# A change to a kernel

A Trainium2 kernel in raw Bass. Each change is traced through the code before it is run; then its result is given, and at the end why.

## The inputs

From the reference program:

~~~python
D_MODEL = 1024
BATCH = 1
SEQ = 1024
DEPTH = 1
HEAD_DIM = 64
D_A = D_MODEL // 4
D_B = 3 * D_MODEL // 8
D_C = 3 * D_MODEL // 8
D_MIX = D_A + D_B + D_C
N_HEADS_A = D_A // HEAD_DIM
N_BLOCKS_B = D_B // HEAD_DIM
N_HEADS_C = D_C // HEAD_DIM
CHUNK = 128
CONV_B = 4
LRU_C = 8.0
LORA_W = 64
LORA_A = 64
LORA_G = 128
D_FF = 2816
CONV_FF = 3
N_MOD = 6
EPS = 1e-6
LN_EPS = 1e-5
GN_EPS = 64e-5
P_A = 2 * D_A
P_B = 2 * D_B
P_C = 3 * D_C + LORA_W + LORA_A + LORA_G
P_IN = P_A + P_B + P_C
_first_inputs = first_inputs
_narrow_inputs = first_inputs
CHUNK_2 = 64
D_MIX_2 = D_MODEL
S5_WIDTH = D_MIX_2 // 2
S5_GROUP = 16
S5_GROUPS = S5_WIDTH // S5_GROUP
S5_STATE = 64
S5_DT_MIN = 0.001
S5_DT_MAX = 0.1
RET_WIDTH = D_MIX_2 - S5_WIDTH
RET_HEADS = 4
RET_DV = RET_WIDTH // RET_HEADS
RET_DK = RET_DV // 2
D_IN = S5_WIDTH + 2 * RET_HEADS * RET_DK + 2 * RET_WIDTH
CONV_W = 3
ROPE_BASE = 10000.0
DEEPNORM_ALPHA = (2.0 * DEPTH) ** 0.25
DEEPNORM_BETA = (8.0 * DEPTH) ** -0.25
def setup_inputs(seed=0):
    out = dict(first_inputs(seed))
    for name, value in second_inputs(seed + 1).items():
        if name != "x":
            out[name + "_2"] = value
    return out
def setup_inputs(seed=0):
    import zlib
    import numpy as np
    out = dict(_drawn_inputs(seed))
    spreads = {}
    factors = {'rwkv_k_k': 2.694, 's5_lambda_re_2': 3.237, 's5_glu_b_2': 8.0, 's5_out_gain_2': 4.303}
    for name, (base, spread) in spreads.items():
        noise = np.random.default_rng([zlib.crc32(name.encode()), seed]).standard_normal(out[name].shape)
        drawn = base * np.exp(spread * noise) if base else spread * noise
        out[name] = __import__('jax').numpy.asarray(drawn.astype(out[name].dtype))
    for name, factor in factors.items():
        out[name] = (out[name] * factor).astype(out[name].dtype)
    return out
~~~

## The kernel

This version passes the check below. Parts that the changes do not touch are left out, as marked.

~~~python
from contextlib import ExitStack
import numpy as np
import concourse.bass as bass
from concourse import mybir
F32 = mybir.dt.float32
BF16 = mybir.dt.bfloat16
F32R = mybir.dt.float32r
I32 = mybir.dt.int32
ALU = mybir.AluOpType
ACT = mybir.ActivationFunctionType
P = 128
D = 1024
S = 1024
# ... lines 14 to 22 left out
CH = 128
NC = S // CH
S5_T = 8
S5_G = 32
S5_N = S // S5_T
# ... lines 28 to 43 left out
for _name, _n in [("ident", 128), ("ones", 128), ("block_ones", 128), ("block_mean", 128), ("causal", 128),
# ... lines 45 to 51 left out
def shape_constants():
    c = np.zeros((P, NCONST), np.float32)
    def put(name, a):
        at, n = CONST[name]
# ... lines 56 to 58 left out
    put("ident", r == k)
# ... lines 60 to 63 left out
    m1 = (r64 % 2 == 1) & (k64 == r64 - 1)
    m1t = (r64 % 2 == 0) & (k64 == r64 + 1)
# ... lines 66 to 70 left out
    heads = np.arange(4, dtype=np.float64)
    lg = np.log1p(-(2.0 ** (-5.0 - heads)))
    same = (r // 64) == (k // 64)
    decay = (np.concatenate([np.where(same, np.exp(np.abs(r - k) * g), 0.0) * 64.0 ** -0.5 for g in lg], 1))
    tcol = np.arange(P)
    xi = np.concatenate([np.exp(((tcol % 64)[None, :] + 1.0) * lg[2 * i + tcol // 64][:, None]) for i in range(2)], 1)
    ret = np.concatenate([decay, xi], 1).astype(np.float32)
    put("ret_zeta", np.stack([np.where(tcol // 64 == j, np.exp((63.0 - (tcol % 64)) * x) * 64.0 ** -0.5, 0.0)
                              for j in range(2) for x in lg], 1))
    put("head0", (r < 64))
    put("head1", (r >= 64))
# ... lines 82 to 88 stand in the diff
    cos, sin = np.cos(ang), np.sin(ang)
    rope = np.stack([np.concatenate([cos] * 4, 0), np.concatenate([-sin, sin] * 2, 0)], 1).astype(np.float32)
    n_row = np.broadcast_to(np.arange(S5_N, dtype=np.float32), (P, S5_N)).copy()
    return {"const": c, "keep": keep, "ret": ret, "rope": rope, "n_row": n_row}
def build(nc, a):
    with ExitStack() as ctx:
        sems, counts = {}, {}
        def E(name):
            if name not in sems:
                sems[name] = ctx.enter_context(nc.semaphore(name))
            return sems[name]
        def sb(name, shape, dt=F32):
            return ctx.enter_context(nc.sbuf_tensor(name, shape, dt))
        with nc.sbuf_tensor("work", [P, 47, S], F32) as W:
            pass
        HR0 = sb("rounded_0_7", [P, 8, S], F32R)
        HR = sb("rhs_rounded", [P, 8, S], F32R)
        HH = sb("hidden_rounded", [P, 11, S], F32R)
        M27 = sb("slots_27_41", [P, 15, S])
        WR = sb("weights_rounded", [P, 3, S], F32R)
        M45 = sb("slots_45_46", [P, 2, S])
        slot_47 = sb("slot_47", [P, S])
        par = sb("par", [P, NVEC])
# ... lines 112 to 118 stand in the diff
        lru_w = W[:, LRUW, 0:768].rearrange("p (g i n) -> p g i n", g=2, i=3)
        PT = [ctx.enter_context(nc.psum_tensor(f"pt{i}", [P, S], F32)) for i in range(4)]
        def w(slot):
            if slot >= 48:
                return EX[:, slot - 48, :]
            return W[:, slot, :] if slot < 47 else slot_47[:, :]
        def col(name, i=0, n=1):
            return par[:, COL[name] + i:COL[name] + i + n]
        def const(name):
            at, n = CONST[name]
            return cst[:, at:at + n]
        def small(at, n=1):
            return sm[:, at:at + n]
        def bank(b):
            return PT[b // 2][:, (b % 2) * 512:(b % 2) * 512 + 512]
# ... lines 134 to 137 left out
        RR, KK, VV, XWA, XG = 21, 24, 27, 30, 31
        Z, B, GG, BV = 0, 3, (6, 7, 32), (33, 34, 37)
# ... lines 140 to 142 left out
        CA, CB_, CC, CD = (8, 9, 10), (11, 12, 13), (14, 15, 38), (39, 40, 41)
# ... lines 144 to 154 left out
        def pt(name):
            return PT[place[name] % 4]
# ... lines 157 to 168 left out
        BESIDE = (("c1", "c4", "c7"), ("c2", "c5", "c8"), ("o0", "o1", "o2"))
        for i in range(3):
            first, second, third = BESIDE[i]
# ... lines 172 to 174 left out
            use(first, "dve")
            use(f"kks{i}", "dve")
            use(f"kkb{i}", "dve")
            use(second, "dve")
            use(f"bon{i}", "dve")
            use(third, "dve")
        for step, later in (("gm", (3,)), ("gv", (4, 5)), ("gb", (6, 7))):
            for i in range(3):
                use(f"{step}{i}", "dve")
# ... lines 184 to 190 left out
        S5_STEPS = {"A": (("br", "act"), ("brs", "act"), ("tp", "dve")), "B": (("xs", "dve"), ("xx", "dve")), "C": (("yy", "act"),)}
        ORDER2 = ["u0", "u1", "u2", "u3", "q0", "q1", ("swap", 0), ("A", 0), ("B", 0), "k0", ("swap", 1), ("C", 0), "k1",
                  ("swap", 2), ("A", 1), ("B", 1), "V0", ("swap", 3), ("C", 1), "g0", ("A", 2), ("B", 2), "V1", ("C", 2), "g1",
                  ("A", 3), ("B", 3), "g2", ("C", 3), "g3"]
# ... lines 195 to 203 left out
        job2 = {nm: n for n, (nm, _) in enumerate(JOBS2)}
# ... lines 205 to 231 left out
        def did(eng, ins, name):
            counts[name] = counts.get(name, 0) + 1
            ins.then_inc(E(name), 1)
            eng.wait_ge(E(name), counts[name])
            return counts[name]
# ... lines 237 to 248 left out
        job1 = {nm: n for n, (nm, _) in enumerate(JOBS1)}
# ... lines 250 to 253 left out
        def p1_lo(n):
            return M45[:, :, :].rearrange("p a n -> p (a n)").bitcast(BF16)[:, (n % 3) * S:(n % 3) * S + S]
# ... lines 256 to 259 left out
        def lo(slot, i):
            return w(slot + i // 2).bitcast(BF16)[:, (i % 2) * S:(i % 2) * S + S]
# ... lines 262 to 278 left out
        def row_sums(pe, name, src, counts):
            claim(pe, name)
            for k, s in enumerate(src):
                pe.wait_ge(E("squares"), counts[k])
                for h in range(2):
                    ins = pe.matmul(pt(name)[0:1, h * 512:h * 512 + 512], const("ones")[:, 0:1],
                                    w(s)[:, h * 512:h * 512 + 512], start=(k == 0), stop=(k == 7), skip_group_check=True)
            ins.then_inc(E("pt_filled"), 1)
        def row_kept(act, name):
            filled(act, name)
            emptied(act, act.activation(w(ROW)[0:1, :], pt(name)[0:1, :], ACT.Copy), name, "act")
        def row_columns(pe, name, row):
            claim(pe, name)
            pe.wait_ge(E("pt_emptied_act"), ordinal[row])
            for st in range(8):
                ins = pe.matmul(pt(name)[:, st:st + 1], w(ROW)[0:1, st * P:(st + 1) * P], const("ones")[0:1, 0:1],
                                start=True, stop=True, skip_group_check=True)
            ins.then_inc(E("pt_filled"), 1)
        def token_rows(pe, name, ready, rows):
            claim(pe, name)
            pe.wait_ge(E(ready[0]), ready[1])
            for st in range(8):
                ins = pe.matmul(pt(name)[:, st * P:(st + 1) * P], rows(st), const("ident"), start=True, stop=True,
                                skip_group_check=True)
            ins.then_inc(E("pt_filled"), 1)
        def one_row(st):
            return small(RS + st).to_broadcast([P, P])
        def head_rows(pe, name, ready, at):
            claim(pe, name)
            pe.wait_ge(E(ready[0]), ready[1])
            for st in range(8):
                for h in range(2):
                    ins = pe.matmul(pt(name)[h * HD:(h + 1) * HD, st * P:(st + 1) * P],
                                    small(at + 2 * st + h).to_broadcast([P, HD]), const("ident"), start=True, stop=True,
# ... lines 313 to 327 left out
        def linear(pe, name, weights, rhs_slots, wait=None, ready=None):
# ... lines 329 to 332 left out
            for h in range(2):
                for k, s in enumerate(rhs_slots):
# ... lines 335 to 338 left out
            ins.then_inc(E("pt_filled"), 1)
        def bank_a(i):
            return PT[i][:, 0:512]
        def bank_b(i):
            return PT[i][:, 512:1024]
        def half(n):
            return slice(64 * n, 64 * n + 64)
# ... lines 346 to 368 stand in the diff
        def wv(i):
            return w(CB_[i])[:, 384:640]
        def zu(i):
            return w(CB_[i])[:, 640:896]
        def rbuf(i):
            return w(CB_[i])[:, 896:1024]
        def seqmaj(i, n, h):
            return w(CC[i])[:, n * P + h * 64:n * P + h * 64 + 64]
        def z_and_mv(i, h, rows):
            return W[rows, CC[i]:CD[i] + 1:CD[i] - CC[i], h * 64:h * 64 + 64]
        def gbuf(i):
            return w(CC[i])[:, 512:576]
        def s_scaled(i):
            return w(CC[i])[:, 576:640]
        def state(i):
            return w(CC[i])[:, 640:704]
        def s_ended(i):
            return w(CC[i])[:, 704:768]
        def both(base, i, step, tt):
            return W[:, base + i:base + i + step + 1:step, tt]
        def core_pool(pool):
            pool.wait_ge(E("pt_filled"), place["c8"] + 1)
            for s in CA + CC:
                did(pool, pool.memset(w(s), 0.0), "core_zeroed")
            def units(c):
                for i in range(3):
                    if c > 1:
                        pool.wait_ge(E("solve_done"), 9 * (c - 2) + 6 + i + 1)
                    did(pool, pool.tensor_copy(inverse(c, i).rearrange("p (x n) -> p x n", x=4),
                                               const("unit").unsqueeze(1).to_broadcast([P, 4, 64])), "inverse_unit")
            units(0)
            pool.wait_ge(E("p_end"), 3)
            for c in range(NC):
                if c < NC - 1:
                    units(c + 1)
                for i in range(3):
                    if c > 0:
                        pool.wait_ge(E("state_new"), 3 * (c - 1) + i + 1)
                    did(pool, pool.tensor_scalar(s_scaled(i), state(i), small(PMID + 8 * i + c), None, ALU.mult), "pool_step")
                    did(pool, pool.tensor_scalar(s_ended(i), s_scaled(i), small(PEND + 8 * i + c), None, ALU.mult),
                        "state_scaled")
        def core_act(act):
# ... lines 411 to 432 stand in the diff
                did(act, act.activation(W[:, CD[0]:CD[2] + 1, 0:P], bank(6)[:, 0:384].rearrange("p (i n) -> p i n", i=3),
                                        ACT.Copy), "mv_kept")
                for i in range(3):
                    act.wait_ge(E("solve_done"), 9 * c + 0 + i + 1)
                    did(act, act.activation(wv(i)[half(0)], bank_a(i)[half(0), 0:256], ACT.Copy), "solve_kept")
                for i in range(3):
                    act.wait_ge(E("solve_done"), 9 * c + 3 + i + 1)
                    did(act, act.activation(wv(i)[half(1)], bank_b(i)[half(1), 0:256], ACT.Copy), "solve_kept")
# ... lines 441 to 480 stand in the diff
            for i in range(3):
# ... lines 482 to 489 stand in the diff
                scores_copy(c, 1)
                add(c, 3)
                scores_copy(c, 2)
                add(c, 4)
                if c < NC - 1:
                    for i in range(3):
                        begin(c + 1, i)
                for i in range(3):
# ... lines 498 to 503 stand in the diff
            def span_of(c):
                return slice(c * CH, (c + 1) * CH)
            def tok(c, q):
                return slice(c * CH + 64 * q, c * CH + 64 * q + 64)
# ... lines 508 to 564 stand in the diff
            def solves(c):
                pe.wait_ge(E("mv_kept"), c + 1)
                for i in range(3):
                    pe.wait_ge(E("inverse_ready"), 18 * c + 15 + i + 1)
                    for h in range(2):
                        for q in range(2):
                            ins = mm(bank_a(i)[half(q), h * P:h * P + P], inv(c, i, h, 1, half(q)), z_and_mv(i, h, half(q)),
                                     q == 0 or h == 0, q == 0)
                    ins.then_inc(E("solve_done"), 1)
                for i in range(3):
                    pe.wait_ge(E("solve_kept"), 9 * c + 0 + i + 1)
                    for h in range(2):
                        ins = mm(bank_b(i)[half(1), h * P:h * P + P], crossing(i, h), wv(i)[half(0), h * P:h * P + P])
                    ins.then_inc(E("solve_done"), 1)
                for i in range(3):
                    pe.wait_ge(E("solve_kept"), 9 * c + 3 + i + 1)
                    for h in range(2):
                        ins = mm(bank_a(i)[half(1), h * P:h * P + P], inv(c, i, h, 1, half(1)),
                                 wv(i)[half(1), h * P:h * P + P], False, True)
                    ins.then_inc(E("solve_done"), 1)
                for i in range(3):
                    pe.wait_ge(E("solve_kept"), 9 * c + 6 + i + 1)
                    for h in range(2):
                        mm(bank_b(i)[half(h), 0:P], zu(i)[:, h * P:h * P + 64], scores(i, h, 1))
                    for h in range(2):
                        ins = mm(bank_b(i)[half(h), P:192], zu(i)[:, h * P:h * P + 64], seqmaj(i, 1, h))
# ... lines 591 to 639 stand in the diff
                    sp.wait_ge(E("w_split"), NJOBS1 - 1 + m)
                else:
                    sp.wait_ge(E("pt_filled"), place[f"o{m - 2}"] + 1)
                sp.dma_start(w(WRAW + (NJOBS1 + m) % 2)[:, 0:640], a["w_out"][m][:, 0:640]).then_inc(E(f"w_in{(NJOBS1 + m) % 2}"), 16)
                if m == 0:
                    sp.wait_ge(E("pt_filled"), place["c8"] + 1)
                    sp.dma_start(W[:, XP[0]:XP[0] + 5, :], a["xT"][:, 0:5, :]).then_inc(E("x_in0"), 16)
# ... lines 647 to 659 left out
        def wout_pe(pe, m, halves):
# ... lines 661 to 665 left out
            for h in halves:
                for k, s in enumerate(YAB):
# ... lines 668 to 676 left out
        def after_core_pe(pe):
            for i in range(3):
                stats_matmuls(pe, f"gm{i}", Z + i, 1, const("block_mean"), None)
            wout_pe(pe, 3, (0, 1))
            for i in range(3):
                pe.wait_ge(E("gn_squares"), i + 1)
                token_sums(pe, f"gv{i}", w(RR + i), heads_of(), 2)
# ... lines 684 to 694 left out
            token_sums(pe, "ss2", w(SQ2[0]), const("ones")[:, 0:1], 1)
# ... lines 696 to 699 left out
            token_sums(pe, "ssf", w(SQF[0]), const("ones")[:, 0:1], 1)
# ... lines 701 to 717 left out
        def after_core_act(act):
            for i in range(3):
                act.wait_ge(E("pt_emptied_dve"), ordinal[f"gm{i}"])
                did(act, act.activation(w(RR + i), w(Z + i), ACT.Square), "gn_squares")
# ... lines 722 to 733 left out
        def after_core_dve(dve):
            def V_(ins, name="dve_step"):
                return did(dve, ins, name)
            for i in range(3):
                dve.wait_ge(E("o_kept"), 3 * (NC - 1) + i + 1)
                filled(dve, f"gm{i}")
                V_(dve.tensor_tensor(w(Z + i), w(Z + i), pt(f"gm{i}")[:, :], ALU.subtract), "pt_emptied_dve")
# ... lines 741 to 748 left out
            for i in range(3):
                filled(dve, f"gb{i}")
                V_(dve.scalar_tensor_tensor(w(Z + i), w(Z + i), col("rwkv_ln_w", i), pt(f"gb{i}")[:, :], ALU.mult, ALU.mult),
                   "pt_emptied_dve")
                V_(dve.scalar_tensor_tensor(w(Z + i), w(Z + i), col("rwkv_ln_b", i), w(BV[i]), ALU.add, ALU.add))
                V_(dve.tensor_tensor(w(YC[i]), w(Z + i), w(GG[i]), ALU.mult), "y_c")
# ... lines 755 to 779 left out
        def add_square(dve, squares, base, k):
            if k >= 1:
                dve.wait_ge(E("squares"), base + k + 1)
# ... lines 783 to 795 left out
        def hidden_lo(j):
            return M27[:, j // 2, :].bitcast(BF16)[:, (j % 2) * S:(j % 2) * S + S]
# ... lines 798 to 814 left out
        def up_pt(t, half, j, g):
            return PT[(FFN_PT[t] + 30 * half + 2 * j + g) % 4]
        def down_pt(t, half, m):
            return PT[(FFN_PT[t] + 30 * half + 2 * FH + m) % 4]
# ... lines 819 to 892 left out
        def right(t, p):
            first, second = slice(0, 512), slice(512, 1024)
            if p == 0:
                return (lambda k: x_hi(t, k)[:, first]), (lambda k: lo(HLO, k)[:, first])
            if p == 1:
                return (lambda k: x_hi(t, 4 + k)[:, first]), (lambda k: lo(HLO, 4 + k)[:, first])
            if p == 6:
                return (lambda k: x_hi(t, 4 + k)[:, second]), (lambda k: lo(HLO, 4 + k)[:, second])
            name = {2: "T3", 3: "T1", 4: "T2", 5: "T4"}[p]
            return (lambda k: t_hi(t, name, k)), (lambda k: t_lo(t, name, k))
        def end_bank(b):
            return PT[(FFN_PT[1] + b // 2) % 4][:, (b % 2) * 512:(b % 2) * 512 + 512]
# ... lines 905 to 914 left out
        def half_of(n):
            return slice(n * 512, n * 512 + 512)
# ... lines 917 to 972 left out
        def ffn_pool(pool, t):
            def low(dst, raw, high, name):
                did(pool, pool.tensor_tensor(dst, raw, high.bitcast(F32), ALU.subtract), name)
            def plain(j, g):
# ... lines 977 to 980 left out
                did(pool, pool.tensor_tensor(flat_hi(at, D).rearrange("p (k n) -> p k n", n=P),
                                             tile_raw(0, j, g).rearrange("p (k n) -> p k n", n=P),
                                             const("ones").unsqueeze(1).to_broadcast([P, D // P, P]), ALU.mult), "pool_step")
# ... lines 984 to 1008 left out
        def ffn_pe(pe, t, later=None):
# ... lines 1010 to 1012 left out
            def passes(out, whi, wlo, ks, rhs_hi, rhs_lo, first, last, wait=None):
                for k in ks:
                    if wait:
                        wait(k)
                    pe.matmul(out, whi[:, k * P:k * P + P], rhs_hi(k), start=first and k == ks[0], stop=False,
# ... lines 1018 to 1034 left out
            def fast(half, j):
# ... lines 1036 to 1046 left out
                for p in range(7):
# ... lines 1048 to 1061 left out
                    ins = passes(tile[:, half_of(h)], flat_hi(at, 512), flat_lo(at, 512), range(4), *right(t, p), p < 4, True)
# ... lines 1063 to 1107 left out
        def ffn_act(act, t, cw, cb, later=None):
            tmp = M27[:, TMPS - 27, :]
            def t_part(name):
                for k in range(4):
# ... lines 1112 to 1114 left out
                    did(act, act.activation(t_hi(t, name, k), t_raw(t, name, k), ACT.Copy), "t_hi")
            def high(half, j, ps):
                for p in ps:
# ... lines 1118 to 1124 left out
                    did(act, act.activation(flat_hi(fast_block(half, j, p), 512), block_raw(half, j, BLOCKS[p]), ACT.Copy),
                        "ffn_w_hi")
            def high_down(half, m):
                down_free(act, t, half, m)
                load_in(act, loads_down(t, half, m))
                did(act, act.activation(flat_hi(down_at(m), WCOLS), down_raw(m), ACT.Copy), "ffn_w_hi")
            def kept(half, j, n):
# ... lines 1132 to 1135 left out
                did(act, act.activation(kept_at(n), up_pt(t, half, j, n % 2)[:, 0:512], ACT.Copy), "ffn_kept")
# ... lines 1137 to 1150 left out
            def hidden(half, j):
                act.wait_ge(E("ffn_product"), FT * t + half * FH + j + 1)
                did(act, act.activation(HH[:, j, :], tmp, ACT.Copy), "ffn_hidden_hi")
# ... lines 1154 to 1201 left out
        def ffn_dve(dve, t, cw, gain, alpha, later=None):
# ... lines 1203 to 1266 left out
            def conv(half, j):
# ... lines 1268 to 1270 left out
                did(dve, dve.scalar_tensor_tensor(tmp[:, 1:], gate[:, :S - 1], col(cw, FT + f), tmp[:, 1:],
                                                  ALU.mult, ALU.add), "dve_step")
                did(dve, dve.scalar_tensor_tensor(tmp[:, 2:], gate[:, :S - 2], col(cw, f), tmp[:, 2:],
# ... lines 1274 to 1465 left out
        def mixer2_pool(pool):
# ... lines 1467 to 1472 left out
            def bc(m, q):
                return m[:, 8 * q:8 * q + 8, :].unsqueeze(2).to_broadcast([P, 8, 8, 16])
            def pw(m, q, rev, j0=0):
# ... lines 1476 to 1478 left out
                return v.rearrange("p j g -> p g j").unsqueeze(3).to_broadcast([P, 8, 8, 16])
            def view(slot):
                return w(slot).rearrange("p (g j c) -> p g j c", g=8, j=8)
            def inputs(q):
# ... lines 1483 to 1485 left out
                for dst, m1, m2, op, sem in ((BR, QR, QI, ALU.add, "br_ready"), (BRS, QI, QR, ALU.subtract, "brs_ready")):
                    G_(pool.tensor_tensor(view(dst), bc(B1, q), pw(m1, q, True), ALU.mult))
# ... lines 1488 to 1518 left out
            for it in ORDER2:
# ... lines 1520 to 1531 left out
                elif it[0] == "B" and it[1] == 0:
# ... lines 1533 to 1543 left out
        def mixer2_pe(pe):
            def mm(o, l, r, start=True, stop=True):
                return pe.matmul(o, l, r, start=start, stop=stop, skip_group_check=True)
            def three(o, whi, wlo, xhi, xlo, first, last):
                mm(o, whi, xhi, first, False)
# ... lines 1549 to 1552 left out
            def proj2(it):
# ... lines 1554 to 1556 left out
                for h in range(2):
                    seq = slice(h * 512, h * 512 + 512)
# ... lines 1559 to 1566 left out
            def first_pair():
# ... lines 1568 to 1570 left out
                for k in range(8):
                    pe.wait_ge(E("x2_split"), k + 1)
                    for n in range(2):
                        for h in range(2):
                            seq = slice(h * 512, h * 512 + 512)
# ... lines 1576 to 1579 left out
            def values(r):
                for v in (2 * r, 2 * r + 1):
                    claim(pe, f"b2v{v}")
                for kp in range(4):
                    n = job2[f"V{r}k{kp}"]
                    pe.wait_ge(E("w_split"), NJOBS1 + n + 1)
                    for s in range(4):
                        tok = slice((4 * r + s) * P, (4 * r + s + 1) * P)
                        v = 2 * r + s // 2
                        out = pt(f"b2v{v}")[:, (s % 2) * 512:(s % 2) * 512 + 512]
                        for k2 in range(2):
                            k = 2 * kp + k2
                            cols = slice(k2 * 512, k2 * 512 + 512)
                            mm(out, hi(H + k)[:, tok], p1_hi(n)[:, cols], k == 0, False)
                        for k2 in range(2):
                            k = 2 * kp + k2
                            cols = slice(k2 * 512, k2 * 512 + 512)
                            mm(out, lo(HLO, k)[:, tok], top_half(p1_hi(n)[:, cols]), False, False)
                        for k2 in range(2):
                            k = 2 * kp + k2
                            cols = slice(k2 * 512, k2 * 512 + 512)
                            ins = mm(out, top_half(hi(H + k)[:, tok]), p1_lo(n)[:, cols], False, k == 7)
# ... lines 1602 to 1612 left out
            def s5_step(step, q):
                if step == "A":
                    pe.wait_ge(E("br_ready"), q + 1)
                    per_group(f"br{q}", lambda o, g: pe.transpose(o, grp(BR, g), const("ident")))
                    pe.wait_ge(E("brs_ready"), q + 1)
                    per_group(f"brs{q}", lambda o, g: pe.transpose(o, grp(BRS, g), const("ident")))
# ... lines 1619 to 1628 left out
                if step == "B":
# ... lines 1630 to 1633 left out
                if step == "C":
# ... lines 1635 to 1642 left out
            for it in ORDER2:
# ... lines 1644 to 1651 left out
                elif it[0] == "swap":
                    i = it[1]
                    linear(pe, f"swap{i}", lambda k: const("swap_halves"), [Q2 + i],
# ... lines 1655 to 1658 left out
            def scores_of(i):
                for hh in range(2):
                    claim(pe, f"sc{2 * i + hh}")
                for st in range(8):
                    tok = slice(st * P, (st + 1) * P)
                    for hh in range(2):
                        rows = slice(64 * hh, 64 * hh + 64)
                        ins = mm(pt(f"sc{2 * i + hh}")[:, tok], w(K2 + i)[rows, tok], w(Q2 + i)[rows, tok])
                        if st == 7:
                            ins.then_inc(E("pt_filled"), 1)
            def keys(i):
                per_group(f"kt{i}", lambda o, st: pe.transpose(o, w(K2 + i)[:, st * P:(st + 1) * P], const("ident")))
# ... lines 1671 to 1691 left out
            def retained(i, st):
# ... lines 1693 to 1708 left out
                for j in range(2):
                    n = 2 * st + j
                    for hh in range(2):
                        rows = slice(64 * hh, 64 * hh + 64)
# ... lines 1713 to 2014 left out
        def mixer2_dve(dve):
            def V_(ins, name="dve_step"):
                return did(dve, ins, name)
# ... lines 2018 to 2087 left out
            for it in ORDER2:
                if isinstance(it, str):
                    continue
                step, q = it
# ... lines 2092 to 2104 left out
                    V_(dve.tensor_tensor(g3(w(TP)), const("ident").unsqueeze(1).to_broadcast([P, 8, P]),
                                         c(DCOL)[:, gs].unsqueeze(2).to_broadcast([P, 8, P]), ALU.mult))
# ... lines 2107 to 2274 left out
        def _(sp):
# ... lines 2276 to 2298 left out
            sp.dma_start(keep[:, :], a["keep"]).then_inc(E("early_in"), 16)
# ... lines 2300 to 2324 left out
        def _(pe):
# ... lines 2326 to 2364 left out
            for g in range(2):
# ... lines 2366 to 2368 left out
                for t in range(4):
                    tok = slice((4 * g + t) * P, (4 * g + t + 1) * P)
# ... lines 2371 to 2422 left out
            for i in range(3):
                first, second, third = BESIDE[i]
# ... lines 2425 to 2446 left out
        def _(act):
            for q in range(2):
                act.dma_start(W[:, X + 2 * q:X + 2 * q + 2, :], a["xT"][:, 2 * q:2 * q + 2, :]).then_inc(E(f"x_in{q}"), 16)
                if q == 0:
                    act.dma_start(cst[:, :], a["const"]).then_inc(E("par_in"), 16)
# ... lines 2452 to 2539 left out
            for i in range(3):
                first, second, third = BESIDE[i]
# ... lines 2542 to 2566 left out
        def _(dve):
            def V_(ins, name="dve_step"):
                return did(dve, ins, name)
# ... lines 2570 to 2686 left out
            for i in range(3):
                first, second, third = BESIDE[i]
# ... lines 2689 to 2724 left out
def second_arrays(g, tiles, spread):
    def stack(top, bottom):
        both = np.concatenate([top.transpose(1, 0, 2), bottom.transpose(1, 0, 2)], 0)
# ... lines 2728 to 2794 left out
~~~

## The check

Each version is built for the chip and then run in the instruction-level simulator with its race detector on. The run must end, and the outputs must be finite and agree with the reference within bounds. A version can fail by a data race, a semaphore race, a deadlock, NaN or inf, wrong values, a read of memory that it has not written, or a refusal by the build. The simulator fills memory that was never written with NaN and refuses most reads of bytes that still belong to an earlier tile. The race detector takes semaphore waits and drains, with what follows from them, as order. Queue order serves between TensorE's matmuls and transposes, except in the row-tile case below; on another engine it does not order a compute instruction's write after an earlier compute instruction's read, whatever the distance. It also counts as data races, when nothing orders them, two engines on one PSUM bank and 32-partition quadrant, reads included; two matmuls from different row tiles of one tiling mode into one bank and quadrant; and two Pool instructions in which different Q7 cores both read or both write the same 16 partitions, the cores being counted from each operand's start partition. A wait on an engine's compute instruction covers its earlier compute instructions. Most reads of SBUF or PSUM bytes last written under another tensor's name are refused, padding included.

## Change 1, to the kernel above

~~~diff
--- before.py
+++ after.py
@@ -82,7 +82,7 @@
     put("sgn_re", np.where(r < 64, -1.0, 1.0))
     put("sgn_im", np.where(r < 64, 1.0, -1.0))
     put("ret_chunk", np.stack([np.exp(64 * lg[2 * i + tcol // 64]) for i in range(2)], 1))
-    keep = np.concatenate([(r < 64) & (k >= 0), r <= k, r < k, r <= k, m1, m1t], 1).astype(np.int32)
+    keep = np.concatenate([(r < 64) & (k >= 0), r <= k, r < k, r <= k, m1, m1t, m1t, m1], 1).astype(np.int32)
     half = 32
     freqs = np.float32(10000.0) ** (-np.arange(half, dtype=np.float32) / np.float32(half))
     ang = (np.arange(S, dtype=np.float32)[None, :] * freqs.astype(np.float32)[:, None]).astype(np.float64)
@@ -112,7 +112,7 @@
         cst = sb("cst", [P, NCONST])
         sm = sb("small", [P, 320])
         bs = sb("sgu_bias", [P, 2, P])
-        keep = sb("keep", [P, 640], I32)
+        keep = sb("keep", [P, 768], I32)
         EX = sb("slots_48_51", [P, 4, S])
         LRUW, LORAW = 34, 51
         lora_w = EX[:, LORAW - 48, 0:768].rearrange("p (g n) -> p g n", g=2)
@@ -346,23 +346,24 @@
         def crossing(i, h):
             return w(CA[i])[half(0), h * 512 + 64:h * 512 + 128]
         def level_t(i, h, n, rows):
-            at = 128 + h * 320 + n * 64
+            at = 128 + (h ^ (i == 2)) * 320 + n * 64
             return w(CD[i])[rows, at:at + 64]
         def level_masks():
             at, n = CONST["level2"][0], 64 * len(LEVELS)
             return cst[:, at:at + n].rearrange("p (b n) -> p b n", n=64).unsqueeze(1).to_broadcast([P, 2, 5, 64])
         def x_of(i):
-            return bank_a(i)[:, 0:128]
+            return PT[i][:, :].rearrange("p (h n) -> p h n", h=2)[:, :, 0:64]
         def t_of(i):
-            return bank_a(i)[:, 128:384]
-        def score_bank(i, h):
-            return (bank_b(0), bank_b(1), bank_b(2), bank(7), bank_b(0), bank_b(1))[2 * i + h]
+            return PT[i][:, 64:832].rearrange("p (k n) -> p k n", n=192)[:, :, 0:64]
+        def score_bank(h):
+            return bank(6 + h)
+        FOUR = {(0, 0): 0, (0, 1): 1, (1, 1): 2, (1, 0): 3}
         def scores(i, h, n):
             return w(CA[i])[:, h * 512 + n * P:h * 512 + n * P + P]
         def inverse(c, i):
             return w(CD[i])[:, 768:1024] if c % 2 else w(CB_[i])[:, 0:256]
         def inv(c, i, h, transposed, rows):
-            at = h * P + transposed * 64
+            at = 64 * FOUR[h, transposed]
             return inverse(c, i)[rows, at:at + 64]
         def xbuf(i):
             return w(CB_[i])[:, 256:384]
@@ -411,22 +412,18 @@
             act.wait_ge(E("core_zeroed"), 6)
             def x_kept(c, n, i):
                 act.wait_ge(E("x_done"), 15 * c + 3 * n + i + 1)
-                did(act, act.activation(xbuf(i), x_of(i), ACT.Copy), "x_kept")
+                did(act, act.activation(xbuf(i).rearrange("p (h n) -> p h n", h=2), x_of(i), ACT.Copy), "x_kept")
             def o_kept(c):
                 for i in range(3):
                     act.wait_ge(E("o_done"), 3 * c + i + 1)
-                    did(act, act.activation(w(Z + i)[:, c * CH:(c + 1) * CH], bank_b(i)[:, 256:384], ACT.Copy), "o_kept")
+                    did(act, act.activation(w(Z + i)[:, c * CH:(c + 1) * CH], bank_a(i)[:, 256:384], ACT.Copy), "o_kept")
             for c in range(NC):
                 for i in range(3):
                     x_kept(c, 0, i)
-                if c > 0:
-                    o_kept(c - 1)
-                for i in range(3):
-                    x_kept(c, 1, i)
                 for i in range(3):
                     act.wait_ge(E("transposed"), 3 * c + i + 1)
-                    did(act, act.activation(w(CC[i])[:, 0:512], bank_b(i), ACT.Copy), "seq_major")
-                for n in range(2, 5):
+                    did(act, act.activation(w(CC[i])[:, 0:512], bank(6 + i % 2), ACT.Copy), "seq_major")
+                for n in range(1, 5):
                     for i in range(3):
                         x_kept(c, n, i)
                 act.wait_ge(E("mv_done"), c + 1)
@@ -441,40 +438,46 @@
                 for i in range(3):
                     act.wait_ge(E("solve_done"), 9 * c + 6 + i + 1)
                     did(act, act.activation(zu(i), bank_a(i)[:, 0:256], ACT.Copy), "solve_kept")
-            o_kept(NC - 1)
-        def l_of(i):
-            return PT[3][:, :].rearrange("p (h n) -> p h n", h=2)[:, :, i * P:(i + 1) * P]
+                o_kept(c)
+        def l_at(i):
+            return 64 + 64 * i
+        def l_four(i):
+            return PT[3][:, :].rearrange("p (k n) -> p k n", n=256)[:, :, l_at(i):l_at(i) + 64]
+        def turned_at(i):
+            return (512, 768, 256)[i]
+        def l_turned(i):
+            first, second = sorted((l_at(i) + 256, turned_at(i)))
+            step = second - first
+            base = min(first, S - 2 * step)
+            return PT[3][:, base:base + 2 * step].rearrange("p (k n) -> p k n", k=2)[:, :, first - base:first - base + 64]
         def core_dve(dve):
             def V_(ins, name="dve_step"):
                 return did(dve, ins, name)
-            def heads(ap):
-                return ap.rearrange("p (h n) -> p h n", h=2)
+            def four(ap):
+                return ap.rearrange("p (k n) -> p k n", k=4)
             dve.wait_ge(E("core_zeroed"), 6)
             dve.wait_ge(E("early_in"), 48)
             def begin(c, i):
                 dve.wait_ge(E("inverse_unit"), 3 * c + i + 1)
                 dve.wait_ge(E("l_done"), c + 1)
-                V_(dve.copy_predicated(heads(inverse(c, i)), keep[:, 512:640].unsqueeze(1).to_broadcast([P, 2, P]), l_of(i)),
-                   "inverse_ready")
+                V_(dve.copy_predicated(four(inverse(c, i)), four(keep[:, 512:768]), l_four(i)), "inverse_ready")
                 V_(dve.tensor_tensor(w(CD[i])[:, P:768].rearrange("p (h b n) -> p h b n", h=2, b=5),
-                                     l_of(i)[:, :, 64:P].unsqueeze(2).to_broadcast([P, 2, 5, 64]),
-                                     level_masks(), ALU.mult), "levels_ready")
+                                     l_turned(i).unsqueeze(2).to_broadcast([P, 2, 5, 64]), level_masks(), ALU.mult),
+                   "levels_ready")
             def add(c, n):
                 for i in range(3):
                     dve.wait_ge(E("t_done"), 15 * c + 3 * n + i + 1)
-                    if n < 4:
-                        V_(dve.tensor_tensor(inverse(c, i), inverse(c, i), t_of(i), ALU.add), "inverse_ready")
-                    else:
-                        turned = heads(inverse(c, i))[:, :, 64:P]
-                        V_(dve.tensor_tensor(turned, turned, heads(t_of(i))[:, :, 64:P], ALU.add), "inverse_ready")
+                    blocks = slice(0, 4) if n < 4 else slice(1, 3)
+                    held = four(inverse(c, i))[:, blocks, :]
+                    V_(dve.tensor_tensor(held, held, t_of(i)[:, blocks, :], ALU.add), "inverse_ready")
             def scores_copy(c, i):
                 dve.wait_ge(E("products_done"), 3 * c + i + 1)
                 for h in range(2):
                     V_(dve.copy_predicated(w(CA[i])[:, h * 512 + 64:h * 512 + 512], keep[:, 64:512],
-                                           score_bank(i, h)[:, 64:512]), "scores_kept")
+                                           score_bank(h)[:, 64:512]), "scores_kept")
             def state_next(c):
                 for i in range(3):
-                    dve.wait_ge(E("o_kept"), 3 * c + i + 1)
+                    dve.wait_ge(E("chunk_done"), 3 * c + i + 1)
                     dve.wait_ge(E("state_scaled"), 3 * c + i + 1)
                     V_(dve.scalar_tensor_tensor(state(i), bank_b(i)[:, 192:256], small(PEND + 8 * i + c), s_ended(i),
                                                 ALU.mult, ALU.add), "state_new")
@@ -482,8 +485,6 @@
                 begin(0, i)
             for c in range(NC):
                 add(c, 0)
-                if c > 0:
-                    state_next(c - 1)
                 add(c, 1)
                 scores_copy(c, 0)
                 add(c, 2)
@@ -498,6 +499,8 @@
                     dve.wait_ge(E("rg_done"), 3 * c + i + 1)
                     V_(dve.tensor_tensor(rbuf(i), bank_b(i)[:, 0:P], w(RR + i)[:, c * CH:(c + 1) * CH], ALU.add), "r_ready")
                     V_(dve.tensor_copy(gbuf(i), bank_b(i)[:, P:192]), "g_ready")
+                if c < NC - 1:
+                    state_next(c)
         def core_pe(pe):
             def mm(out, lhs, rhs, start=True, stop=True):
                 return pe.matmul(out, lhs, rhs, start=start, stop=stop, skip_group_check=True)
@@ -508,57 +511,70 @@
             def l_products(c):
                 if c > 0:
                     pe.wait_ge(E("mv_kept"), c)
+                def l(i, at, h, q, out, first, second):
+                    return mm(PT[3][half(out), at:at + 64], w(first + i)[half(h), tok(c, q)], w(second + i)[half(h), tok(c, q)])
                 for i in range(3):
-                    for x, (left, right) in enumerate(((Z + i, B + i), (B + i, Z + i))):
-                        for h, q in ((0, 0), (1, 1), (0, 1), (1, 0)):
-                            at = h * 512 + i * P + x * 64
-                            ins = mm(PT[3][half(q), at:at + 64], w(left)[half(h), tok(c, q)], w(right)[half(h), tok(c, q)])
+                    at = l_at(i)
+                    l(i, at, 0, 0, 0, Z, B)
+                    l(i, at + 512, 1, 1, 1, B, Z)
+                    l(i, at, 0, 1, 1, Z, B)
+                    l(i, at + 512, 1, 0, 0, B, Z)
+                    l(i, at + 256, 0, 0, 0, B, Z)
+                    l(i, at + 768, 1, 0, 1, Z, B)
+                    ins = l(i, at + 256, 0, 1, 1, B, Z)
+                    if i == 2:
+                        ins.then_inc(E("l_even"), 1)
+                    l(i, at + 768, 1, 1, 0, Z, B)
+                for i in range(3):
+                    if i == 2:
+                        pe.wait_ge(E("l_even"), c + 1)
+                    for q in range(2):
+                        ins = l(i, turned_at(i), 1, q, 1 - q, B, Z)
                 ins.then_inc(E("l_done"), 1)
             def level_x(c, n):
                 for i in range(3):
                     pe.wait_ge(E("inverse_ready"), 18 * c + 3 * n + i + 1)
                     if n == 0:
                         pe.wait_ge(E("levels_ready"), 3 * c + i + 1)
+                        if c > 0:
+                            pe.wait_ge(E("o_kept"), 3 * (c - 1) + i + 1)
+                            pe.wait_ge(E("state_new"), 3 * (c - 1) + i + 1)
                     for h in range(2):
                         for q in range(2):
-                            ins = mm(x_of(i)[half(q), h * 64:h * 64 + 64], level_t(i, h, n, half(q)),
-                                     inv(c, i, h, 0, half(q)))
+                            ins = mm(x_of(i)[half(q), h, :], level_t(i, h, n, half(q ^ h)), inv(c, i, h, 0, half(q ^ h)))
                     ins.then_inc(E("x_done"), 1)
             def level_t_step(c, n):
                 for i in range(3):
                     pe.wait_ge(E("x_kept"), 15 * c + 3 * n + i + 1)
+                    if n < 4:
+                        for h in range(2):
+                            for q in range(2):
+                                mm(t_of(i)[half(q ^ h), FOUR[h, 0], :], inv(c, i, h, 1, half(q)),
+                                   xbuf(i)[half(q), h * 64:h * 64 + 64])
                     for h in range(2):
                         for q in range(2):
-                            if n < 4:
-                                mm(t_of(i)[half(q), h * P:h * P + 64], inv(c, i, h, 1, half(q)),
-                                   xbuf(i)[half(q), h * 64:h * 64 + 64])
-                        for q in range(2):
-                            ins = mm(t_of(i)[half(q), h * P + 64:h * P + P], xbuf(i)[half(q), h * 64:h * 64 + 64],
+                            ins = mm(t_of(i)[half(q), FOUR[h, 1], :], xbuf(i)[half(q), h * 64:h * 64 + 64],
                                      inv(c, i, h, 1, half(q)))
                     ins.then_inc(E("t_done"), 1)
-            def transposes(c):
-                for i in range(3):
-                    if c > 0:
-                        pe.wait_ge(E("o_kept"), 3 * (c - 1) + i + 1)
-                        pe.wait_ge(E("state_new"), 3 * (c - 1) + i + 1)
-                    for x, s in enumerate((Z + i, B + i, KK + i, VV + i)):
-                        ins = pe.transpose(bank_b(i)[:, x * P:x * P + P], w(s)[:, span_of(c)], const("ident"))
-                    ins.then_inc(E("transposed"), 1)
+            def transposes(c, i):
+                if i == 2:
+                    pe.wait_ge(E("seq_major"), 3 * c + 1)
+                for x, s in enumerate((Z + i, B + i, KK + i, VV + i)):
+                    ins = pe.transpose(bank(6 + i % 2)[:, x * P:x * P + P], w(s)[:, span_of(c)], const("ident"))
+                ins.then_inc(E("transposed"), 1)
             def products(c, i):
                 tt = span_of(c)
-                pe.wait_ge(E("seq_major"), 3 * c + (2, 3, 3)[i])
-                if i == 2:
-                    pe.wait_ge(E("scores_kept"), 6 * c + 2)
-                for h in range(2):
-                    mm(score_bank(i, h)[:, 256:512], w(KK + i)[half(h), tt], both(Z, i, 21, tt)[half(h)])
-                for h in range(2):
-                    mm(score_bank(i, h)[:, 128:256], w(B + i)[half(h), tt], w(RR + i)[half(h), tt])
-                for h in range(2):
-                    ins = mm(score_bank(i, h)[half(0), 64:128], w(B + i)[half(h), tok(c, 0)], w(Z + i)[half(h), tok(c, 1)])
+                if i == 0:
+                    pe.wait_ge(E("seq_major"), 3 * c + 3)
+                else:
+                    pe.wait_ge(E("scores_kept"), 6 * c + 2 * i)
+                for x, s in enumerate((B + i, KK + i)):
+                    for h in range(2):
+                        ins = mm(score_bank(h)[:, x * 256:x * 256 + 256], w(s)[half(h), tt], both(Z, i, 21, tt)[half(h)])
                 ins.then_inc(E("products_done"), 1)
             def values(c):
+                pe.wait_ge(E("scores_kept"), 6 * c + 6)
                 for i in range(3):
-                    pe.wait_ge(E("scores_kept"), 6 * c + 2 * i + 2)
                     for h in range(2):
                         ins = mm(bank(6)[:, i * P + h * 64:i * P + h * 64 + 64], scores(i, h, 2), seqmaj(i, 3, h))
                 ins.then_inc(E("mv_done"), 1)
@@ -591,49 +607,54 @@
                     ins.then_inc(E("rg_done"), 1)
             def ends(c):
                 for i in range(3):
+                    for h in range(2):
+                        mm(bank_a(i)[half(h), 256:384], zu(i)[:, h * P + 64:h * P + P], scores(i, h, 1), True, False)
+                    for h in range(2):
+                        mm(bank_a(i)[half(h), 256:384], seqmaj(i, 3, h), scores(i, h, 3), False, False)
+                if c < NC - 1:
+                    for i in range(3):
+                        pe.wait_ge(E("g_ready"), 3 * c + i + 1)
+                        for h in range(2):
+                            mm(bank_b(i)[half(h), 192:256], seqmaj(i, 2, h), seqmaj(i, 3, h), True, False)
+                        for h in range(2):
+                            mm(bank_b(i)[half(h), 192:256], seqmaj(i, 1, h), zu(i)[:, h * P + 64:h * P + P], False, False)
+                for i in range(3):
                     pe.wait_ge(E("r_ready"), 3 * c + i + 1)
-                    pe.wait_ge(E("g_ready"), 3 * c + i + 1)
                     pe.wait_ge(E("state_scaled"), 3 * c + i + 1)
                     for h in range(2):
-                        mm(bank_b(i)[half(h), 256:384], zu(i)[:, h * P + 64:h * P + P], scores(i, h, 1), True, False)
-                    for h in range(2):
-                        mm(bank_b(i)[half(h), 256:384], seqmaj(i, 3, h), scores(i, h, 3), False, False)
-                    for h in range(2):
-                        ins = mm(bank_b(i)[half(h), 256:384], s_scaled(i)[half(h)], rbuf(i)[half(h)], False, True)
+                        ins = mm(bank_a(i)[half(h), 256:384], s_scaled(i)[half(h)], rbuf(i)[half(h)], False, True)
+                    ins.then_inc(E("o_done"), 1)
                     if c < NC - 1:
                         for h in range(2):
-                            mm(bank_b(i)[half(h), 192:256], seqmaj(i, 2, h), seqmaj(i, 3, h), False, False)
-                        for h in range(2):
-                            mm(bank_b(i)[half(h), 192:256], seqmaj(i, 1, h), zu(i)[:, h * P + 64:h * P + P], False, False)
-                        for h in range(2):
                             ins = mm(bank_b(i)[half(h), 192:256], gbuf(i)[half(h)], s_scaled(i)[half(h)], False, True)
-                    ins.then_inc(E("o_done"), 1)
+                        ins.then_inc(E("chunk_done"), 1)
             pe.wait_ge(E("pt_emptied_dve"), ordinal["o2"])
             pe.wait_ge(E("core_zeroed"), 6)
             l_products(0)
             for c in range(NC):
                 level_x(c, 0)
+                transposes(c, 0)
+                transposes(c, 1)
                 level_t_step(c, 0)
-                if c > 0:
-                    ends(c - 1)
+                transposes(c, 2)
                 level_x(c, 1)
-                transposes(c)
                 level_t_step(c, 1)
                 products(c, 0)
                 level_x(c, 2)
+                level_t_step(c, 2)
                 products(c, 1)
-                level_t_step(c, 2)
                 level_x(c, 3)
+                level_t_step(c, 3)
                 products(c, 2)
-                level_t_step(c, 3)
                 level_x(c, 4)
+                level_t_step(c, 4)
                 values(c)
-                level_t_step(c, 4)
                 if c < NC - 1:
                     l_products(c + 1)
                 solves(c)
-            ends(NC - 1)
+                ends(c)
             pe.wait_ge(E("o_kept"), 3 * NC)
+            pe.wait_ge(E("g_ready"), 3 * NC)
         def after_core_sp(sp):
             for m in range(8):
                 if m < 2:
~~~

### Trace

1. Hunks in order.
- `keep` constant: two more 64-column masks, `m1t, m1`. SBUF `keep` goes 640→768 int32 columns (+512 bytes per partition).
- Address helpers: `level_t`, `x_of`, `t_of`, `score_bank`, `FOUR`, `inv`. These move X and T across both banks of PT[0..2] and put the scores in banks 6 and 7.
- `core_act`: 3-D `x_kept`; `o_kept` reads `bank_a`; `seq_major` reads `bank(6 + i % 2)`; `o_kept(c)` closes each chunk.
- `core_dve`: `l_four`, `l_turned`, four-block `begin` and `add`; `state_next(c)` moves to the chunk's end and waits `chunk_done`.
- `core_pe`: new L placement with `l_even`, swapped row halves for head 1, split transposes, wider products, rearranged `ends`, new order, and a final wait on `g_ready`.

2. Mask widths. The first four masks are 128 wide (512 columns). `m1`/`m1t` were 64 each, since 640 was full, and four of them give 768. `four(keep[:,512:768])` is [P,4,64] in the order m1, m1t, m1t, m1. The DMA is `keep[:, :]` from `a["keep"]`; the DRAM declaration is left out, as are NVEC and NCONST, so the total cannot be formed. Growth is small.

3. L addresses. `l_at` = 64, 128, 192. `l_four` takes at, +256, +512, +768. Turned blocks sit at 512, 768 and 256, offset 0 of their 256-blocks, so nothing overlaps. By `FOUR`:
- Block 0 is head 0 plain (Z,B).
- Block 1 is head 0 transposed (B,Z).
- Block 2 is head 1 transposed, written (q=1→out 1, q=0→out 0).
- Block 3 is head 1 plain, written q=0→out 1, q=1→out 0, that is, with halves swapped.

Both halves of every block are written. The masks match the plain/transposed roles, and m1/m1t use `r64`, so a swap of halves leaves them right.

4. `l_turned`.
- i=0: first 320, second 512, step 192, base 320, window 320:704, columns 320 and 512.
- i=1: 384 and 768, step 384, base min(384,256)=256, window 256:1024 of n=384, offset 128 → 384 and 768.
- i=2: 256 and 448, step 192, base 256 → 256 and 448, so head 1 comes first.

`level_t` uses `h ^ (i == 2)`, which undoes exactly that. All slices have 2·step columns inside 1024.

5. Do L matmuls from different row tiles meet in one bank? Everything with h=0 goes to columns below 512 (bank 6), and everything with h=1 to bank 7, except turned i=2 at 256: row tile 1 into bank 6. Before it, `pe.wait_ge(E("l_even"), c + 1)`. The increment is on `l(i, at + 256, 0, 1, 1, B, Z)` for i=2, the last row-0 matmul to bank 6 (the one after goes to at+768). One increment per call, so c+1 is exact. Later row-0 writes to bank 6 in `products` come after l_done → DVE → `inverse_ready`. Closed.

6. Level values for head 1. `level_x` uses rows `half(q ^ h)`. For h=1, turned L and plain inverse at half(1-q) both hold tokens q, so X lands at half(q) in natural order. `level_t_step` forms inv·X with natural transposed inverse and writes plain T to `half(q ^ h)`, which is swapped again and matches block 3. Transposed T goes to natural `half(q)`. `solves` uses only transposed inverses, which are natural. Values agree.

7. Row tiles in PT[i]. Offsets of `t_of` are 64, 256, 448 and 640, so blocks 0, 1 and 2 lie in bank a and block 3 in bank b.
- Bank a: the 64-row matmuls write half q always from row tile q (x h=0, T blocks 0–2, solves, `s_scaled` half(h)).
- Bank b: half 0 from row 1, half 1 from row 0 (x h=1, block 3), and `crossing` is row 0 → half 1.

The exception is `gbuf(i)[half(h)]` → bank b half(h), which opposes that mapping. Before it, crossing's result went through `solve_done`, `solve_kept`, `rg_done` and `g_ready`, which `ends` waits for. After it, `level_x(c+1, 0)` waits `state_new` 3c+i+1, behind `chunk_done`. With c=0, i=2 the value is 3, chunk 0's third. Both sides are closed.

8. Engines sharing banks of PT[i]. ACT reads X in both banks, and the T matmuls wait `x_kept` first. DVE reads T in both banks, and `level_x(n+1)` waits `inverse_ready` 18c+3(n+1)+i+1. Each chunk gives 3+15 increments, so 18 is right. `solves` waits 18c+15+i+1, after add 4, whose blocks 1:3 are exactly the transposed pair. `ends` writes `bank_a` 256:384 after ACT's zu read (`solve_kept`, waited before the rg matmuls as 9c+6+i+1 for every i). It writes bank b after `g_ready`, which follows `r_ready` on DVE. While ACT reads bank a(i) for `o_kept`, PE is in bank b(i) or another PT. Closed.

9. Banks 6 and 7. `transposes(c,0)` and `(c,1)` follow `level_x(c,0)`, which waited `levels_ready` for all three i, so L is fully read. `transposes(c,2)` reuses bank 6 after `seq_major` 3c+1. `products(c,0)` waits 3c+3; products i waits `scores_kept` 6c+2i. Row tile h goes to bank 6+h only. `values` waits 6c+6; `l_products(c+1)` waits `mv_kept` c+1. No overlap remains.

10. Score contents. Columns 0:256 are B against (Z,R), 256:512 are KK against (Z,R). The copy takes 64:512, and mask `(r < 64)` limits 64:128 to B's first half against Z's second, as before. 128:256 is B·R, 256:384 K·Z, 384:512 K·R, so the indices stay.

11. Accumulation flags. The Trainium skill's PSUM page says a starting matmul clears written bits over the whole bank in the quadrants it writes. In `ends`, each bank a(i) half gets one start, and the later adds carry False with no other start in that bank and half. Bank b's 192:256 group now has its own start; r and g there were read already. The solve's False for q=1, h=1 relies on the earlier h=0 start in bank a half 1, unchanged. Sums hold.

12. Deadlock, chunk c. PE: x0, tr0, tr1, t0, tr2, x1, t1, p0, x2, t2, p1, x3, t3, p2, x4, t4, values, L(c+1), solves, ends. DVE: add0, add1, s0, add2, s1, add3, s2, add4, begin(c+1), r/g, state. ACT's `seq_major` 0..2 sit between x_kept(0) and x_kept(1); tr2 needs only x_kept(0) and `seq_major` 3c+1. products(c,2) needs s1, behind add2, whose t2 is issued. `begin(c+1)` needs l_done, from L after `mv_kept`, and Pool's units, which wait only on chunk c-1's solves. Pool's scaling waits `state_new` of c-1, already posted at that chunk's end; `ends(c)` waits it. At c=7, L, begin, `chunk_done` and `state_new` are all skipped together under `NC - 1`. No cycle.

13. SBUF reuse. `seq_major(c+1)` overwrites CC after `transposed`, behind `ends(c)` on PE. `rbuf` and `gbuf` of c+1 follow `chunk_done` waits of c. `s_scaled` is rewritten after `state_new`, which follows both of its readers. `o_kept` writes Z chunk c after every PE read of it; l_products(c+1) reads other tokens. The tail waits `o_kept` 24 and `g_ready` 24, which covers the last readers of both banks.

14. Operands: activation and tensor_tensor take 3-D patterns of equal shape with at most one PSUM input and start at partition 0; matmul outputs stay inside one bank (448:512, 640:704). Legal.

15. Weighing: no fault found. The riskiest new access is the row-1 turned block into bank 6, closed by `pe.wait_ge(E("l_even"), c + 1)`, then the `gbuf` row tile in bank b, closed by the `state_new` wait. What remains is unseen space and declaration lines. The forecast is a pass.

Verdict before the run: it passes the check (chance of passing: 88 in 100).

### Result

The version passed the check. It also gave the right result on a Trainium2 chip.

## Why change 1 passed

A near version failed with a data race:

~~~text
PsumBankConflict: PSUM bank conflict (core 0): PE WRITE(pt3) and the earlier DVE READ(pt3) both use PSUM bank 6, partitions 0-31, and nothing orders them: the earlier instruction is DVE instruction #301 and engine PE is only synchronized with DVE instructions through #300.
Prior Instruction I-20191 : DVE CopyPredicated wait:S[products_done]>=3 out=[dt.float32@work_set+10304:[[48128, 128], [1, 448]]] in=[dt.int32@keep_set+64:[[768, 128], [1, 448]], dt.float32@pt3_set+64:[[1024, 128], [1, 448]]]  update:S[scores_kept]++1
[cut]
~~~

From that version to this one:

~~~diff
--- before.py
+++ after.py
@@ -574,6 +574,6 @@
                 ins.then_inc(E("products_done"), 1)
             def values(c):
+                pe.wait_ge(E("scores_kept"), 6 * c + 6)
                 for i in range(3):
-                    pe.wait_ge(E("scores_kept"), 6 * c + 2 * i + 2)
                     for h in range(2):
                         ins = mm(bank(6)[:, i * P + h * 64:i * P + h * 64 + 64], scores(i, h, 2), seqmaj(i, 3, h))
~~~

The easiest place to break was `values`. Change 1's `score_bank(h)` returns `bank(6 + h)`, so all three pairs' scores pass through bank 6, and `values` writes bank 6 as well. `values` with i=0 must therefore wait for the last score reader, not only for its own pair's scores in SBUF. `pe.wait_ge(E("scores_kept"), 6 * c + 6)` does this, since each chunk makes 3·2 = 6 increments.

The near version waited `6 * c + 2 * i + 2` inside the loop, which is 2 for c=0, i=0. Its message names a DVE `CopyPredicated` with `products_done>=3`, reading `pt3_set+64`. That is c=0, i=2, h=0 in `scores_copy`, the fifth `scores_kept`. `level_x(c, 4)` had ordered PE only behind `add(c, 3)`, likely instruction #300; the next DVE instruction is #301, this copy. The PE write is likely the first `values` matmul, which the message does not name.

In the kernel before the change the per-i wait sufficed, because the old `score_bank` listed `bank_b(0)`, `bank_b(1)`, `bank_b(2)` and `bank(7)`, never bank 6.

The rule that two engines may not meet in one bank and quadrant comes from the task's check, the message and the Trainium skill's PSUM page, which calls it a hardware error.

The trace in hindsight. The forecast was right. Step 9 decided it: "`values` waits 6c+6" is the line that the near version lacks, though the step does not say that `values` with i=0 would otherwise meet the i=2 score copy in bank 6. Step 15 names `l_even` as the riskiest access; the near version's run shows the `values` wait failing when weakened.

Step 14 is false in part: "tensor_tensor take 3-D patterns". The `levels_ready` operation uses `to_broadcast([P, 2, 5, 64])`, a 4-D pattern.

The other counts hold: 18 `inverse_ready`, 6 `scores_kept` and 9 `solve_kept` per chunk, 24 at the tail. Steps 2 and 15 left space and declarations open on unprinted lines; the passing build settles them.

To carry over. When a change moves several stages' PSUM data into a bank that a later matmul group writes, check that the group's first write waits for the last read of that bank by another engine, not only for the data it consumes itself.
